# A change to a kernel

A Trainium2 kernel in raw Bass. Each change is traced through the code before it is run; then its result is given, and at the end why.

## The inputs

From the reference program:

~~~python
D_MODEL = 2048
BATCH = 1
SEQ = 512
DEPTH = 1
DEC_BATCH = 8
DEC_SEQ = 1
PAST_LEN = 4096
PAGE_SIZE = 128
D_HG = D_MODEL // 2
D_NSA = D_MODEL - D_HG
HG_DK = 128
HG_DV = 128
HG_HEADS = D_HG // HG_DK
HG_CHUNK = 32
NSA_DH = 64
NSA_HEADS = D_NSA // NSA_DH
NSA_KV_HEADS = 4
NSA_GROUP = NSA_HEADS // NSA_KV_HEADS
KV_DIM = NSA_KV_HEADS * NSA_DH
CMP_L = 32
CMP_D = 16
CMP_R = CMP_L // CMP_D
CMP_HID = 2 * NSA_DH
SLC_L = 64
N_SEL = 16
WINDOW = 512
SLC_QBLK = 16
WIN_QBLK = 128
D_IN = 4 * D_HG + 2 * D_NSA + 6 * KV_DIM + 3 * NSA_HEADS
ALPHA = (2.0 * DEPTH) ** 0.25
BETA = (8.0 * DEPTH) ** -0.25
LN_EPS = 1e-5
RMS_EPS = 1e-6
FORCED_SCORE = 1e4
kernel_name = 'hymba_hgrn2_nsa_decode_step'
_drawn_inputs = setup_inputs
def setup_inputs(seed: int = 0) -> dict:
    key = jax.random.key(seed)
    ks = jax.random.split(key, 16)
    nrm = jax.random.normal
    f32 = jnp.float32
    n_pages = PAST_LEN // PAGE_SIZE
    n_pool = (DEC_BATCH * n_pages * 5) // 4
    win_buf = min(WINDOW, PAST_LEN)
    x_prompt = nrm(ks[0], (BATCH, SEQ, D_MODEL), f32)
    x_sample = nrm(ks[1], (DEC_BATCH, DEC_SEQ, D_MODEL), f32)
    cache_kv = nrm(ks[2], (DEPTH, n_pool, PAGE_SIZE, 4, NSA_KV_HEADS, NSA_DH), f32)
    cache_win = nrm(ks[3], (DEPTH, DEC_BATCH, win_buf, 2, NSA_KV_HEADS, NSA_DH), f32)
    state_hgrn = 0.5 * nrm(ks[4], (DEPTH, DEC_BATCH, HG_HEADS, HG_DK, HG_DV), f32)
    page_table = jax.random.permutation(ks[5], n_pool)[:DEC_BATCH * n_pages].reshape(DEC_BATCH, n_pages).astype(jnp.int32)
    w_in = nrm(ks[6], (DEPTH, D_MODEL, D_IN), f32) * D_MODEL ** -0.5
    hg_lb = nrm(ks[7], (DEPTH + 1, D_HG), f32)
    hg_norm_g = 1.0 + 0.02 * nrm(ks[8], (DEPTH, D_HG), f32)
    cmp_w1 = nrm(ks[9], (DEPTH, 2, CMP_L, NSA_DH, CMP_HID), f32) * (CMP_L * NSA_DH) ** -0.5
    cmp_w2 = nrm(ks[10], (DEPTH, 2, CMP_HID, NSA_DH), f32) * CMP_HID ** -0.5
    cmp_pe = 0.5 * nrm(ks[11], (DEPTH, 2, CMP_L, NSA_DH), f32)
    w_out = nrm(ks[12], (DEPTH, D_MODEL, D_MODEL), f32) * (BETA * D_MODEL ** -0.5)
    ln_g = 1.0 + 0.02 * nrm(ks[13], (DEPTH, D_MODEL), f32)
    ln_b = 0.02 * nrm(ks[14], (DEPTH, D_MODEL), f32)
    return {'x_prompt': x_prompt, 'x_sample': x_sample, 'cache_kv': cache_kv, 'cache_win': cache_win,
            'state_hgrn': state_hgrn, 'page_table': page_table, 'w_in': w_in, 'hg_lb': hg_lb,
            'hg_norm_g': hg_norm_g, 'cmp_w1': cmp_w1, 'cmp_w2': cmp_w2, 'cmp_pe': cmp_pe,
            'w_out': w_out, 'ln_g': ln_g, 'ln_b': ln_b}
def setup_inputs(seed=0):
    import zlib
    import numpy as np
    out = dict(_drawn_inputs(seed))
    spreads = {}
    factors = {'cache_kv': 7.487, 'hg_norm_g': 8.0, 'ln_g': 2.755, 'ln_b': 2.788}
    for name, (base, spread) in spreads.items():
        noise = np.random.default_rng([zlib.crc32(name.encode()), seed]).standard_normal(out[name].shape)
        drawn = base * np.exp(spread * noise) if base else spread * noise
        out[name] = jnp.asarray(drawn.astype(out[name].dtype))
    for name, factor in factors.items():
        out[name] = (out[name] * factor).astype(out[name].dtype)
    return out
~~~

## The kernel

This version passes the check below. Parts that the changes do not touch are left out, as marked.

~~~python
from contextlib import ExitStack
import numpy as np
import concourse.bass as bass
from concourse import mybir
F32 = mybir.dt.float32
I32 = mybir.dt.int32
U32 = mybir.dt.uint32
ALU = mybir.AluOpType
ACT = mybir.ActivationFunctionType
AX_X = mybir.AxisListType.X
P = 128
D = 2048
KT = D // P
# ... lines 14 to 18 left out
HG = 8
# ... lines 20 to 80 left out
def _prompt_constants():
    c = np.zeros((P, L_N), np.float32)
    r = np.arange(P)
    for n, L in enumerate(LEVELS):
        s, t = r[:, None], r[None, :]
        c[:, L_LEV + n * P:L_LEV + (n + 1) * P] = (
            (s // (2 * L) == t // (2 * L)) & (s % (2 * L) < L) & (t % (2 * L) >= L))
    c[:, L_LEV + 7 * P:L_LEV + 8 * P] = np.eye(P)
    c[:, L_RST:L_RST + SEQ] = (np.arange(SEQ) % P != 0)
    for q in range(NQT):
        c[:, L_CM + 32 * q:L_CM + 32 * q + PCMP] = (
            np.arange(PCMP)[None, :] * CD + CL - 1 <= q * P + r[:, None])
    return c
def _semaphores(nc, ctx, prefix=""):
    made = []
    def release():
        nc.clear_and_free_semaphores(made)
        nc.all_engine_barrier()
    def sem(name):
        made.append(nc.alloc_semaphore(prefix + name))
        return made[-1]
    ctx.callback(release)
    return sem
class Leads:
    def __init__(self, *sems):
        self.sems = sems
    def give(self, eng):
        for s in self.sems:
            eng.sem_inc(s, 1)
    def after(self, eng, s, n):
        eng.wait_ge(s, n + any(s is x for x in self.sems))
def hgrn_phase(nc, io, keep):
    const, masks, oT = keep["const"], keep["masks"], keep["oT"]
    cst = lambda a, n: const[:, a:a + n]
    ident, ones = cst(C_ID, P), cst(C_ONE, P)
    with ExitStack() as ctx:
        sb = lambda name, shape, dt=F32: ctx.enter_context(nc.sbuf_tensor(name, shape, dt))
        ps = lambda name, shape: ctx.enter_context(nc.psum_tensor(name, shape, F32))
        sem = _semaphores(nc, ctx)
        xT, w = keep["xT"], keep["w"]
        raw = [sb(n, [P, T]) for n in ("hfT", "hiT", "hqT", "hgT")]
        hf, hi, hq, hg = raw
        lbin = sb("lbin", [P, 2, HG])
        lbx = sb("lbx", [P, 5, HG])
        normg = sb("normg", [P, HG])
        hp = sb("hp", [P, 4])
        en, ep = sb("en", [P, T]), sb("ep", [P, T])
        fT, kT = sb("fT", [P, T]), sb("kT", [P, T])
        logf, A = sb("logf", [P, SEQ]), sb("A", [P, SEQ])
        EA, kd = sb("EA", [P, SEQ]), sb("kd", [P, SEQ])
        qA = sb("qA", [P, SEQ])
        X = [sb(f"X{L}", [P, SEQ]) for L in LEVELS]
        Vn, kdn = sb("Vn", [P, NQT, P]), sb("kdn", [P, NQT, P])
        M, AT = sb("M", [P, NLEV, P]), sb("AT", [P, NQT, P])
        St = sb("St", [P, NQT, P])
        Sold, Snew = sb("Sold", [P, NB, P]), sb("Snew", [P, NB, P])
# ... lines 137 to 143 stand in the diff
        x_in, par_in, pgp_in = [sem(f"x_in{a}") for a in range(8)], sem("par_in"), sem("pgp_in")
        w_first = [sem(f"w_first{a}") for a in range(3)]
        w_in = [sem("w_in0"), sem("w_in1")]
        proj, evac = sem("proj"), sem("evac")
        lb_m, lb_s, lb_e, lb_r = sem("lb_m"), sem("lb_s"), sem("lb_e"), sem("lb_r")
        hp_ready = sem("hp_ready")
        exps, fk, fk1, lf, scan = sem("exps"), sem("fk"), sem("fk1"), sem("lf"), sem("scan")
        dlev, elev, xlev = sem("dlev"), sem("elev"), sem("xlev")
        dlast, elast, kd_r, qa_r = sem("dlast"), sem("elast"), sem("kd_r"), sem("qa_r")
        v_t, v_e, s_t, s_e = sem("v_t"), sem("v_e"), sem("s_t"), sem("s_e")
        v_out, vb_in, kv_r, sf, snew = sem("v_out"), sem("vb_in"), sem("kv_r"), sem("sf"), sem("snew")
        kd_t, kd_e, ds = sem("kd_t"), sem("kd_e"), sem("ds")
        lv, mk, at, st = sem("lv"), sem("mk"), sem("at"), sem("st")
        gs, o_c = sem("gs"), sem("o_c")
        o_p, o_e, sqs, ms, lnm, rs_r = sem("o_p"), sem("o_e"), sem("sqs"), sem("ms"), sem("lnm"), sem("rs_r")
        eg, g1, g2, gg_r, nr, fin = sem("eg"), sem("g1"), sem("g2"), sem("gg_r"), sem("nr"), sem("fin")
        old_in, st_out, new_out = sem("old_in"), sem("st_out"), sem("new_out")
        leads = Leads(st, o_e, lnm, fk, fin, at, st_out, new_out, snew)
        after = leads.after
        block = ctx.enter_context(nc.Block())
        @block.gpsimd
        def _(pool):
            leads.give(pool)
        @block.sync
        def _(sp):
            for a in range(4):
                sp.dma_start(w[0][:, 4 * a:4 * a + 4], io["w_in"][0][:, 4 * a:4 * a + 4]).then_inc(
                    w_first[a] if a < 3 else w_in[0], 16)
                for k in (4 * a, 4 * a + 2):
                    sp.dma_start(xT[:, k:k + 2], io["xT"][:, k:k + 2]).then_inc(x_in[k // 2], 16)
            sp.dma_start(w[1], io["w_in"][1]).then_inc(w_in[1], 16)
            sp.dma_start(lbin[:], io["hg_lb"]).then_inc(par_in, 16)
            sp.dma_start(normg[:], io["norm_g"]).then_inc(par_in, 16)
            sp.dma_start(const[:], io["const"]).then_inc(par_in, 16)
            sp.dma_start(masks[:], io["masks"]).then_inc(par_in, 16)
            sp.dma_start(keep["pgp"][:], io["pages"].rearrange("o (c g) -> (o c) g", g=NPAGE // 2)).then_inc(pgp_in, 16)
            def load(h, js):
                for j in js:
                    after(sp, proj, 4 * h + j - 1)
                    sp.dma_start(w[j % 2], io["w_in"][bass.ds(4 * h + j, 1)]
                                 .rearrange("a p k e -> p (a k) e")).then_inc(w_in[j % 2], 16)
            def load_kept(s):
                after(sp, proj, 4 * HG + s - 1)
                sp.dma_start(w[s % 2], io["w_in"][4 * HG + KV0 + s]).then_inc(w_in[s % 2], 16)
            def states(h, last):
                after(sp, st, 4 * h + 4)
                sp.dma_start(io["hgrn_prompt"][bass.ds(h, 1)].rearrange("a k v -> k (a v)"),
                             St[:, 3, :]).then_inc(st_out, 16)
                after(sp, snew, h + 1)
                sp.dma_start(io["hgrn_sample"][:, bass.ds(h, 1)].rearrange("b a k v -> k (b a) v"),
                             Snew[:]).then_inc(new_out, 16)
                if not last:
                    load_state(h + 1)
            def load_state(h):
                sp.dma_start(Sold[:], io["state"][:, bass.ds(h, 1)]
                             .rearrange("b a k v -> k (b a) v")).then_inc(old_in, 16)
# ... lines 200 to 219 left out
        def _(pe):
            def project(h, j, first, end):
                b = j % 2
                entry = isinstance(h, int) and h == 0 and j == 0
                if first == 0:
                    if not entry:
                        after(pe, w_in[b], 32 * h + 16 * (j // 2 + 1))
                    if not (isinstance(h, int) and 4 * h + j < 2):
                        after(pe, evac, 4 * h + j - 1)
                for k in range(first, end):
                    if entry and k % 4 == 0:
                        after(pe, w_first[k // 4] if k < 12 else w_in[0], 16)
                    if entry and k % 2 == 0:
                        after(pe, x_in[k // 2], 16)
                    for a in range(2):
                        mm = nc.tensor.matmul(pj[b][:, a, 0:TH], w[b][:, k, :], xT[:, k, a * TH:(a + 1) * TH],
                                              start=(k == 0), stop=(k == KT - 1))
                if end == KT:
                    mm.then_inc(proj, 1)
# ... lines 239 to 273 left out
                    after(pe, at, 4 * h + c + 1)
                    nc.tensor.matmul(pO[:, cols], Vn[:, c, :], AT[:, c, :], start=True, stop=(c == 0))
                    if c:
                        after(pe, st, 4 * h + c)
                        after(pe, qa_r, h + 1)
                        nc.tensor.matmul(pO[:, cols], St[:, c - 1, :], qA[:, cols], start=False, stop=True)
                after(pe, st, 4 * h + 4)
                after(pe, snew, h + 1)
                for b in range(NB):
                    mm = nc.tensor.matmul(pM[:, 0, b:b + 1], Snew[:, b, :], hq[:, SEQ + b:SEQ + b + 1],
                                          start=True, stop=True)
                mm.then_inc(o_p, 1)
            def mean_squares(h):
                after(pe, sqs, h + 1)
                after(pe, mk, 4 * h + 4)
                nc.tensor.matmul(lev[:, 0:4, :], ones, sq[:, 0:SEQ], start=True, stop=True)
                nc.tensor.matmul(lev[:, 4, 0:NB], ones, sq[:, SEQ:T], start=True, stop=True).then_inc(ms, 1)
            for j in range(4):
                project(0, j, 0, KT)
            after(pe, par_in, 64)
            with pe.Fori(0, HG - 1) as i:
                project(i + 1, 0, 0, KT)
                turn_values(i)
                project(i + 1, 1, 0, 8)
                turn_decayed(i)
                project(i + 1, 1, 8, KT)
                state_terms(i)
                levels(i, 0)
                project(i + 1, 2, 0, 8)
                levels(i, 1)
                project(i + 1, 2, 8, 12)
                levels(i, 2)
                project(i + 1, 2, 12, KT)
                levels(i, 3)
                project(i + 1, 3, 0, 8)
                outputs(i)
                project(i + 1, 3, 8, KT)
                mean_squares(i)
            h = HG - 1
            project(HG, 0, 0, KT)
            turn_values(h)
            project(HG, 1, 0, 8)
            turn_decayed(h)
            project(HG, 1, 8, KT)
            state_terms(h)
            levels(h, 0)
            project(HG, 2, 0, 4)
            levels(h, 1)
            project(HG, 2, 4, 8)
            levels(h, 2)
            project(HG, 2, 8, 12)
            levels(h, 3)
            project(HG, 2, 12, KT)
            project(HG, 3, 0, 3)
            outputs(h)
# ... lines 329 to 334 stand in the diff
                after(act, proj, 4 * h + j + 1)
                if free:
                    after(act, *free)
                nc.scalar.activation(raw[j][:].rearrange("p (a t) -> p a t", a=2), pj[j % 2][:, :, 0:TH],
                                     ACT.Copy).then_inc(evac, 1)
            def keep_strip(j):
                after(act, proj, 4 * HG + j + 1)
                nc.scalar.activation(keep["old"][:, j].rearrange("p (a t) -> p a t", a=2), pj[j % 2][:, :, 0:TH],
                                     ACT.Copy).then_inc(evac, 1)
            def first(h):
                after(act, evac, 4 * h + 1)
                after(act, fk, h)
                nc.scalar.activation(en[:], hf[:], ACT.Sigmoid)
                nc.scalar.activation(ep[:], hf[:], ACT.Sigmoid, scale=-1.0).then_inc(exps, 1)
                after(act, evac, 4 * h + 4)
                after(act, fin, h)
                nc.scalar.activation(gg[:], hg[:], ACT.Sigmoid).then_inc(eg, 1)
                after(act, fk1, h + 1)
                nc.scalar.activation(logf[:], fT[:, 0:SEQ], ACT.Ln).then_inc(lf, 1)
                after(act, dlast, h + 1)
                nc.scalar.activation(EA[:], A[:], ACT.Exp)
                nc.scalar.activation(kd[:], kd[:], ACT.Exp).then_inc(elast, 1)
                for n in range(7):
                    after(act, dlev, 7 * h + n + 1)
                    nc.scalar.activation(X[n][:], X[n][:], ACT.Exp).then_inc(elev, 1)
            def values(h):
                after(act, v_t, h + 1)
                nc.scalar.activation(Vn[:], pM[:], ACT.Copy).then_inc(v_e, 1)
            def give_values(h):
                after(act, s_e, h + 1)
                nc.scalar.dma_start(io["v_rows"], vrow[:]).then_inc(v_out, 16)
            def take_values(h):
                after(act, v_out, 16 * h + 16)
                after(act, snew, h)
                nc.scalar.dma_start(vB[:], io["v_rows"].unsqueeze(0).to_broadcast([P, NB, P])).then_inc(vb_in, 16)
            def decayed(h):
                after(act, kd_t, h + 1)
                nc.scalar.activation(kdn[:], pM[:], ACT.Copy).then_inc(kd_e, 1)
            def norm(h):
                after(act, ms, h + 1)
                nc.scalar.activation(rs[:, 0:SEQ].rearrange("p (a b) -> p a b", a=4), lev[:, 0:4, :], ACT.Ln,
                                     scale=1.0 / P, bias=const[:, C_EPS:C_EPS + 1]).then_inc(lnm, 1)
                nc.scalar.activation(rs[:, SEQ:T], lev[:, 4, 0:NB], ACT.Ln,
                                     scale=1.0 / P, bias=const[:, C_EPS:C_EPS + 1]).then_inc(lnm, 1)
                after(act, lnm, 2 * h + 2)
                nc.scalar.activation(rs[:], rs[:], ACT.Exp, scale=-0.5).then_inc(rs_r, 1)
            after(act, lb_s, 1)
            nc.scalar.activation(lbx[:, 1:3, :], lbx[:, 1:3, :], ACT.Exp).then_inc(lb_e, 1)
            for j in range(4):
                empty(0, j)
            with act.Fori(0, HG - 1) as i:
                first(i)
                empty(i + 1, 0)
                values(i)
                decayed(i)
# ... lines 390 to 519 left out
    def end(self):
        assert self.k == self.n, self.k
def need(eng, sem, n):
    if n > 0:
        eng.wait_ge(sem, n)
def middle_phase(nc, io, keep):
    const, oT, gS, qS, ngS = (keep[n] for n in ("const", "oT", "gS", "qS", "ngS"))
    xT, w = keep["xT"], keep["w"]
    w1, w2v, hb = keep["w1"], keep["w2v"], keep["hb"]
    ident = const[:, C_ID:C_ID + P]
    STEPS, NU = 2 * G, 1 + 2 * NQT
    SLOTS, LAG_T, LAG_V = STEPS * NU + 3, 2, 3
    OWN = (STEPS - 1) * NU + 2
    HEAD = NKV + 2
    order = [4 * HG + KV0 + s for s in range(NKV)] + [4 * HG + BG0, 4 * HG]
    for i in range(STEPS):
        if i + 1 < STEPS:
            order.append(4 * HG + i + 1)
        order.append(4 * HG + NG0 + i)
    q_strip = lambda i: NKV + 1 if i == 0 else HEAD + 2 * (i - 1)
    ng_strip = lambda i: HEAD + 2 * i + (i + 1 < STEPS)
    share = {}
    for i in range(STEPS):
        if i + 1 < STEPS:
            parts = [(q_strip(i + 1), n) for n in (3, 3, 3, 3, 4)] + [(ng_strip(i), 4)] * 4
        else:
            parts = [(ng_strip(i), 2)] * 8
        done = {}
        for u, (s, n) in enumerate(parts):
            a = done.get(s, 0)
            share[i * NU + u] = (s, a, a + n)
            done[s] = a + n
    with ExitStack() as ctx:
        sb = lambda name, shape, dt=F32: ctx.enter_context(nc.sbuf_tensor(name, shape, dt))
        ps = lambda name, shape: ctx.enter_context(nc.psum_tensor(name, shape, F32))
        sem = _semaphores(nc, ctx, "m_")
        old = keep["old"]
        Kr = sb("Kr", [P, 4, T])
        NV = sb("NV", [P, NQT, NKV * P])
        kvn = sb("kv_new", [NB, NKV * P])
        PT = sb("PT", [P, 2, 2, 13 * P])
        q = [sb(f"mq{n}", [P, T]) for n in range(2)]
        ng = [sb(f"mng{n}", [P, T]) for n in range(2)]
        th = sb("th", [P, T])
        gN = sb("gN", [P, NQT, P])
        kcT, vc = sb("kcT_p", [P, 2, PCMP]), sb("vc_p", [32, KVH * DH])
        cs, cneg = sb("cs", [P, 2, NQT, 32]), sb("cneg", [P, NQT, 32])
        cmx, cden, crd = sb("cmx", [P, 2 * NQT]), sb("cden", [P, 2 * NQT]), sb("crd", [P, 2, NQT])
        pe_in = sb("pe_in", [P, 2, CL // 2])
        mx, nm = [sb(f"mx{n}", [P, 2]) for n in range(2)], [sb(f"nm{n}", [P, 2]) for n in range(2)]
        den, rd = [sb(f"den{n}", [P, 2]) for n in range(2)], [sb(f"rd{n}", [P, 2]) for n in range(4)]
        flat = old[:].rearrange("p s t -> p (s t)")
        Pb = [flat[:, n * 1024:(n + 1) * 1024].rearrange("p (a n) -> p a n", a=2) for n in range(3)]
        PTc = flat[0:32, 3072:4096].rearrange("p (a n) -> p a n", a=2)
        flat = PT[:].rearrange("p b a n -> p (b a n)")
# ... lines 575 to 581 stand in the diff
        turned, copied, new_c, bg_s = sem("turned"), sem("copied"), sem("new_c"), sem("bg_s")
        rows_out, new_out = sem("rows_out"), sem("new_out")
        xc, bias_r = sem("xc"), sem("bias_r")
        hid, hsig, hs_r, kct, kc_r = sem("hid"), sem("hsig"), sem("hs_r"), sem("kct"), sem("kc_r")
        s_p, m_d, m_x, nm_r, p_e = sem("s_p"), sem("m_d"), sem("m_x"), sem("nm_r"), sem("p_e")
        c_w, rd_a, rd_r, sc_r, sc_v, pt = (sem(n) for n in ("c_w", "rd_a", "rd_r", "sc_r", "sc_v", "pt"))
        pe_a, pe_v, pv, th_r, ng_r, fin = sem("pe_a"), sem("pe_v"), sem("pv"), sem("th_r"), sem("ng_r"), sem("fin")
        cn = sem("cn")
        pag_w, pag_t, pag_f, row_r, x_read = sem("pag_w"), sem("pag_t"), sem("pag_f"), sem("row_r"), sem("x_read")
        pagw, pagf = th[0:2 * NB, 0:P].rearrange("p (g s) -> p g s", g=NPAGE // 2), th[:, P:P + 2 * NB]
        row, X1 = keep["row"], keep["X1"]
        block = ctx.enter_context(nc.Block())
        def home(s):
            if s < NKV:
                kind, hp = divmod(s, 2)
                return (Kr[:, (kind - 2) + hp, :] if kind in (2, 4) else
                        old[:, {0: 0, 1: 2, 3: 4, 5: 6}[kind] + hp, :])
            if s == NKV:
                return bgT
            for i in range(STEPS):
                if s == q_strip(i):
                    return q[i % 2][:]
                if s == ng_strip(i):
                    return ng[i % 2][:]
        def bank(s):
            return pS[0] if s < HEAD and s % 2 else pj
        def before(s):
            return s - 2 if s <= HEAD else s - 1
        def unit(U):
            i, u = divmod(U, NU)
            hp, g = divmod(i, G)
            br, qt = (None, None) if u == 0 else divmod(u - 1, NQT)
            return i, hp, g, br, qt
        def blocks(br, par, qt):
            return PT[:, br, par].rearrange("p (b n) -> p b n", n=P)[:, qt:4 * qt + 1:3, :]
        @block.sync
        def _(sp):
            sp.dma_start(pe_in[:], io["pe"]).then_inc(par_in, 16)
            sp.dma_start(w1[:], io["w1"]).then_inc(par_in, 16)
            sp.dma_start(w2v[:], io["w2"]).then_inc(par_in, 16)
            def load(s):
                need(sp, proj, s - 1)
                sp.dma_start(w[s % 2], io["w_in"][order[s]]).then_inc(w_in[s % 2], 16)
            def rows(name, a, n):
                for c in range(NQT):
                    sp.dma_start(io[name][c * P:(c + 1) * P], NV[:, c, a:a + n]).then_inc(rows_out, 16)
            for s in range(6, len(order)):
                load(s)
                if s == 11:
                    sp.wait_ge(copied, 8)
                    rows("kv_prompt", 0, 1024)
                if s == 15:
                    sp.wait_ge(copied, 12)
                    rows("win_prompt", 1024, 512)
                    sp.wait_ge(new_c, 3)
# ... lines 637 to 641 left out
        def _(pe):
            def project(s, a, b):
                if a == 0:
                    need(pe, w_in[s % 2], 16 * (s // 2 - 2))
                    need(pe, evac, before(s) + 1)
                for k in range(a, b):
                    for n in range(2):
                        mm = nc.tensor.matmul(bank(s)[:, n, 0:TH], w[s % 2][:, k, :], xT[:, k, n * TH:(n + 1) * TH],
                                              start=(k == 0), stop=(k == KT - 1))
                if b == KT:
                    mm.then_inc(proj, 1)
                elif s == len(order) - 1:
                    mm.then_inc(x_read, 1)
            def page_rows():
                pe.wait_ge(pag_w, 1)
                nc.tensor.transpose(pS[1][:, 1, 400:400 + 2 * NB], pagw.rearrange("p g s -> p (g s)"),
                                    ident[0:2 * NB, 0:2 * NB]).then_inc(pag_t, 1)
            def turn(s):
                pe.wait_ge(evac, s + 1)
                need(pe, copied, s - 1)
                src, out = home(s), (pT, pO)[s % 2]
                for c in range(NQT):
                    mm = nc.tensor.transpose(out[:, c * P:(c + 1) * P], src[:, c * P:(c + 1) * P], ident)
                if s < NKV:
                    need(pe, new_c, s // 4)
                    mm = nc.tensor.transpose(pS[1][0:NB, 0, (s % 4) * P:(s % 4 + 1) * P], src[:, SEQ:T], ident)
                mm.then_inc(turned, 1)
# ... lines 669 to 689 left out
                mm.then_inc(kct, 1)
            def scores(U):
                i, hp, g, br, qt = unit(U)
                if br is None:
                    pe.wait_ge(evac, q_strip(i) + 1)
                    if U == 0:
                        pe.wait_ge(kc_r, 2)
                if U == 1:
                    pe.wait_ge(new_c, 3)
                need(pe, p_e, U - 1)
                for qr in range(NQT) if br is None else (qt,):
                    for par in range(2):
                        rows = slice(par * DH, (par + 1) * DH)
                        if br is None:
                            out, keys = pS[U % 2][:, par, 32 * qr:32 * qr + PCMP], kcT[rows, hp, :]
                        else:
                            n = (qt + 1) * P
                            out, keys = pS[U % 2][:, par, 0:n], Kr[rows, 2 * br + hp, 0:n]
                        mm = nc.tensor.matmul(out, q[i % 2][rows, qr * P:(qr + 1) * P], keys, start=True, stop=True)
                mm.then_inc(s_p, 1)
            def turn_weights(U, par):
                i, hp, g, br, qt = unit(U)
                if U < OWN:
                    pe.wait_ge(sc_r, 2 * U + par + 1)
                else:
                    pe.wait_ge(sc_v, 2 * (U - OWN) + par + 1)
                if U == 0 and par == 0:
                    pe.wait_ge(copied, NKV)
                    pe.wait_ge(bg_s, 1)
                if par == 0:
                    need(pe, pe_v, U)
                else:
                    pe.wait_ge(pe_a, U + 1)
                if br is None:
                    for qr in range(NQT):
                        mm = nc.tensor.transpose(pT[0:PCMP, qr * P:(qr + 1) * P], cs[:, par, qr, 0:PCMP], ident)
                else:
                    for c in range(qt + 1):
                        mm = nc.tensor.transpose(pT[:, c * P:(c + 1) * P], Pb[U % 3][:, par, c * P:(c + 1) * P], ident)
                mm.then_inc(pt, 1)
            def values(U):
                i, hp, g, br, qt = unit(U)
                pe.wait_ge(pe_a, U + 1)
                pe.wait_ge(pe_v, U + 1)
                if br is None:
                    need(pe, fin, i)
                    for par in range(2):
                        h = 2 * hp + par
                        mm = nc.tensor.matmul(pO[par * DH:(par + 1) * DH, :], vc[0:PCMP, h * DH:(h + 1) * DH],
                                              PTc[0:PCMP, par, :], start=True, stop=False)
                else:
                    for c in range(NQT):
                        for par in range(2):
                            a = ((2 * br + 3) * 2 + hp) * P + par * DH
                            mm = nc.tensor.matmul(pO[par * DH:(par + 1) * DH, c * P:SEQ], NV[:, c, a:a + DH],
# ... lines 745 to 763 stand in the diff
                s, a, b = share.get(t, (0, 0, 0))
                mid = (a + b + 1) // 2
                if mid > a:
                    project(s, a, mid)
                if 0 <= t - LAG_T < STEPS * NU:
                    turn_weights(t - LAG_T, 0)
                if b > mid:
                    project(s, mid, b)
                if 0 <= t - LAG_T < STEPS * NU:
                    turn_weights(t - LAG_T, 1)
                U = t - LAG_V
                if 0 <= U < STEPS * NU and U % NU in (0, NQT, 2 * NQT):
                    values(U)
        @block.scalar
        def _(act):
            def empty(s):
                act.wait_ge(proj, s + 1)
                for i in range(2, STEPS):
                    if s == q_strip(i):
                        act.wait_ge(s_p, NU * (i - 1))
                    if s == ng_strip(i):
                        act.wait_ge(fin, i - 1)
                nc.scalar.activation(home(s).rearrange("p (a t) -> p a t", a=2), bank(s)[:, :, 0:TH],
                                     ACT.Copy).then_inc(evac, 1)
            def gates():
                act.wait_ge(turned, NKV + 1)
                nc.scalar.activation(gN[:].rearrange("p c n -> p (c n)"), pT[:], ACT.Sigmoid).then_inc(bg_s, 1)
                act.wait_ge(evac, NKV + 1)
                for n in range(3):
                    nc.scalar.activation(gS[0:16, n, :], bgT[32 * n:32 * n + 16, SEQ:T], ACT.Sigmoid)
            def hidden():
                act.wait_ge(hid, 2)
                out = pS[1][:, 1, 0:320].rearrange("p (a h n) -> p a h n", a=2, h=KVH + 1)
                for kind in range(2):
                    nc.scalar.activation(sg[:, kind], out[:, kind, 0:KVH, 0:PCMP], ACT.Sigmoid,
                                         bias=hb[:, kind:kind + 1]).then_inc(hsig, 1)
            def exps(U):
                i, hp, g, br, qt = unit(U)
                act.wait_ge(nm_r, U + 1)
                if br is None:
                    nc.scalar.activation(cs[:], cs[:], ACT.Exp, scale=SCALE).then_inc(p_e, 1)
                    return
                need(act, pt, 2 * (U - 2))
                n = (qt + 1) * P
                for par in range(2):
                    ins = nc.scalar.activation(Pb[U % 3][:, par, 0:n], pS[U % 2][:, par, 0:n], ACT.Exp,
                                               bias=nm[U % 2][:, par:par + 1], scale=SCALE,
                                               accum_out=den[U % 2][:, par:par + 1])
                ins.then_inc(p_e, 1)
            def empty_weights(U):
                i, hp, g, br, qt = unit(U)
                act.wait_ge(pt, 2 * U + 1)
                need(act, pv, 3 * (i - 1) + (0 if br is None else br + 1) + 1)
                if br is None:
                    nc.scalar.activation(PTc[0:PCMP, 0, :], pT[0:PCMP, :], ACT.Copy).then_inc(pe_a, 1)
# ... lines 819 to 825 left out
            act.sem_inc(evac, 4)
# ... lines 827 to 832 left out
            for t in range(SLOTS):
# ... lines 834 to 838 left out
                if b == KT:
# ... lines 840 to 844 left out
        def _(pool):
# ... lines 846 to 870 left out
            def page(r):
                if r < CD - 1:
                    pool.wait_ge(x_read, r + 1)
                else:
                    pool.wait_ge(proj, len(order))
                pool.indirect_dma_start(
                    out=X1[:, r, :], out_offset=None, in_=pairs,
                    in_offset=bass.IndirectOffsetOnAxis(ap=row[:, 1, r:r + 1], axis=0)).then_inc(keep["x_in1"][r // 8], 16)
# ... lines 879 to 887 left out
        def _(v):
            V = nc.vector
            cm = keep["masks"][:, L_CM:L_CM + NQT * 32].rearrange("p (q n) -> p q n", q=NQT)
# ... lines 891 to 986 left out
            V.tensor_copy(pagw, keep["pgp"][:].unsqueeze(2).to_broadcast(
                [2 * NB, NPAGE // 2, P // (NPAGE // 2)])).then_inc(pag_w, 1)
            for s in range(NKV):
# ... lines 990 to 998 left out
                if s == 5:
                    V.tensor_copy(keep["ksS"][:], Kr[:, 0:2, SEQ:T])
# ... lines 1001 to 1020 left out
def decode_output_phase(nc, io, keep):
    const, oT, gS, qS, ngS = (keep[n] for n in ("const", "oT", "gS", "qS", "ngS"))
    w1, w2v, hb = (keep[n] for n in ("w1", "w2v", "hb"))
# ... lines 1024 to 1033 left out
    with ExitStack() as ctx:
        sb = lambda name, shape, dt=F32: ctx.enter_context(nc.sbuf_tensor(name, shape, dt))
        ps = lambda name, shape: ctx.enter_context(nc.psum_tensor(name, shape, F32))
        sem = _semaphores(nc, ctx, "d_")
        X = [sb("Xr0", [P, CD, 2 * KVH * DH]), keep["X1"]]
# ... lines 1039 to 1061 left out
        row = keep["row"]
        pages = pg[0:KVH, 0:NB * NPAGE].bitcast(I32)
        tb = [ps(f"dtb{n}", [P, 512]) for n in range(2)]
        pH = [ps(f"dpH{n}", [P, 512]) for n in range(2)]
        pK, pO = ps("dpK", [P, 512]), ps("dpO", [P, 512])
        pS = ps("dpS", [P, 1024])
# ... lines 1068 to 1079 left out
        x_in = [[sem("x_in0a"), sem("x_in0b")], keep["x_in1"]]
# ... lines 1081 to 1096 left out
        block = ctx.enter_context(nc.Block())
# ... lines 1098 to 1146 left out
        def program(eng, do):
            for p, g in PASSES:
                for n in range(NS):
                    do["product"](p, g, n)
                    then = following(p, g)
                    if n < 8 and then:
                        do["turn"](*then, n)
# ... lines 1154 to 1255 left out
        def _(pe):
# ... lines 1257 to 1260 left out
            def turn(g, b, u):
                k, half = g % 2, half_of(g)
                a, hp, jg = u % 2, u // 2 % 2, u // 4
                if u % 4 == 0:
                    pe.wait_ge(x_in[half][jg], 128 * b + 128)
                bank = free((g, b, u))
                for j in range(4):
                    mm = nc.tensor.transpose(tb[bank][:, j * P:(j + 1) * P],
                                             X[half][:, 2 * (4 * jg + j) + a, (2 * k + hp) * P:(2 * k + hp + 1) * P],
                                             ident)
                mm.then_inc(tr[bank], 1)
# ... lines 1272 to 1293 left out
            def output(i, k):
# ... lines 1295 to 1301 left out
                mm = nc.tensor.matmul(pH[i % 2][:], oT[:, k, t * P:(t + 1) * P], wo[c % 2][:, k, :],
                                      start=(k == 0), stop=(k == KT - 1))
                if k == KT - 1:
                    mm.then_inc(mm_r, 1)
            def output_rows(i):
# ... lines 1307 to 1309 left out
                for k in range(KT):
                    q = k % NQ4
                    mm = nc.tensor.matmul(pS[32 * q:32 * q + NB, 0:512], oT[:, k, SEQ:T], wo[n][:, k, :],
                                          start=(k < NQ4), stop=(k >= KT - NQ4))
# ... lines 1314 to 1440 left out
            for u in range(8):
                turn(0, 0, u)
            nc.tensor.matmul(pH[1][0:RS, 0:3 * NB], const[0:R, C_SEL:C_SEL + RS], gS[:].rearrange("p n b -> p (n b)"),
                             start=True, stop=True).then_inc(gp, 1)
            program(pe, {
                "product": product, "turn": turn, "end": lambda p, g: None, "second": second, "scores": scores,
# ... lines 1447 to 1451 left out
            for i in range(2 * NQT + 1, 4 * NQT):
# ... lines 1453 to 1459 left out
                for k in range(KT):
# ... lines 1461 to 1498 left out
        def _(act):
# ... lines 1500 to 1534 left out
            program(act, {
                "product": lambda p, g, n: None, "turn": lambda g, b, u: empty(nc.scalar, g, b, u), "end": end,
# ... lines 1537 to 1547 left out
        def _(v):
# ... lines 1549 to 1594 left out
            def turned(b):
# ... lines 1596 to 1600 left out
                v.sem_inc(ev[bank], 1)
# ... lines 1602 to 1640 left out
            def quarter(q, empty_quarter):
                def do(b):
# ... lines 1643 to 1646 left out
                    else:
# ... lines 1648 to 1650 left out
                        V.tensor_copy(KgT[:, :, NSLC - 1:NSLC], keep["ksS"][:, :, b:b + 1]).then_inc(kn_r, 1)
# ... lines 1652 to 1666 left out
            def chosen_turned(b):
# ... lines 1668 to 1672 left out
                v.sem_inc(ev[bank], 1)
            def newest_turned(b):
# ... lines 1675 to 1678 left out
                v.sem_inc(ev[bank], 1)
# ... lines 1680 to 1697 left out
            def done(b):
# ... lines 1699 to 1708 left out
                v.sem_inc(ev[bank], 1)
# ... lines 1710 to 1747 left out
            r3 = rb[:].rearrange("p b (g a) -> p (b g) a", a=2)
            for a in range(2):
                ins = V.tensor_scalar(r3[:, :, a:a + 1], pages.unsqueeze(2), float(PAGE), float(SL * a),
                                      ALU.mult, ALU.add)
            ins.then_inc(rb_r, 1)
            v.wait_ge(rb_r, 1)
            v.wait_ge(seam, 2)
            v.wait_ge(init, 7)
            program(v, {
                "product": lambda p, g, n: None, "turn": lambda g, b, u: empty(V, g, b, u), "end": end,
                "second": second, "queries": queries, "scores": scores, "weights": weights, "turned": turned,
                "sums": sums, "first": first, "values": values, "acc": weigh, "slots": slots, "bases": bases,
                "rows": rows, "SCORES": chosen_scores, "WSCORES": newest_scores, "TURNED": chosen_turned,
                "WTURNED": newest_turned, "SCALE": chosen_scaled,
                "WSCALE": newest_scaled, "SUM": add_up, "DONE": done, **quarters()})
            v.wait_ge(gb_in, 16)
            for i in range(2 * NQT + 1, 3 * NQT):
                add(i)
            add_rows(0)
            for t in range(2):
                add(3 * NQT + t)
                norm(t, t, P)
            add_rows(1)
            add(3 * NQT + 2)
            norm(2, 2, P)
            add_rows(2)
            add_rows(3)
            norm(3, NQT, NB)
            add(3 * NQT + 3)
            norm(4, 3, P)
def build(nc, io):
    with ExitStack() as ctx:
        def tile(stack, name, shape, dt=F32):
            keep[name] = stack.enter_context(nc.sbuf_tensor(name, shape, dt))
            return keep[name]
        keep = {}
        io["v_rows"] = nc.dram_tensor("v_rows", (NB, P), F32, kind="Internal").ap()
        tile(ctx, "const", [P, C_N])
        tile(ctx, "oT", [P, KT, T])
        tile(ctx, "gS", [16, 3, NB])
        tile(ctx, "qS", [P, NQ, NB])
        tile(ctx, "ngS", [P, NG, NB])
        tile(ctx, "w1", [P, 2, CL // 2, 2 * DH])
        tile(ctx, "w2v", [P, 2, DH])
        tile(ctx, "hb", [P, 2])
        tile(ctx, "pgp", [2 * NB, NPAGE // 2], I32)
        tile(ctx, "row", [P, 2 * NB, CD], I32)
        tile(ctx, "ksS", [P, 2, NB])
        tile(ctx, "xT", [P, KT, T])
        keep["X1"] = keep["xT"][:].rearrange("p k t -> p (k t)")[:, 0:CD * 2 * KVH * DH].rearrange(
            "p (r e) -> p r e", r=CD)
        keep["x_in1"] = [nc.alloc_semaphore(f"x_in1_kept{n}") for n in range(2)]
        ctx.callback(lambda: nc.clear_and_free_semaphores(keep["x_in1"]))
        with ExitStack() as early:
            tile(early, "masks", [P, L_N])
# ... lines 1803 to 1808 stand in the diff
def _columns():
    d = np.arange(P)
    hq0, hf0, hi0, hg0, nq0 = (n * HG * P for n in range(5))
    kv0 = nq0 + KVH * G * DH
    bg0 = kv0 + 6 * KVH * DH
    ng0 = bg0 + NW
    strips = [c + h * P + d for h in range(HG) for c in (hf0, hi0, hq0, hg0)]
    own = [((2 * hp + d // DH) * G + g) * DH + d % DH for hp in range(2) for g in range(G)]
    strips += [nq0 + o for o in own]
    strips += [kv0 + s * P + d for s in range(NKV)]
    strips += [ng0 + o for o in own]
    strips.append(np.where(d % 32 < KVH * G, np.minimum(bg0 + d // 32 * KVH * G + d % 32, bg0 + NW - 1), -1))
    return strips, own
def kernel(x_prompt, x_sample, cache_kv, cache_win, state_hgrn, page_table, w_in, hg_lb, hg_norm_g,
           cmp_w1, cmp_w2, cmp_pe, w_out, ln_g, ln_b):
    import concourse.bacc as bacc
    from concourse.bass_utils import run_bass_kernel_spmd
    f = lambda a: np.asarray(a)
    x = np.concatenate([f(x_prompt)[0], f(x_sample)[:, 0]], 0)
    strips, own = _columns()
    wi = f(w_in)[0].reshape(KT, P, -1)
    wi = np.concatenate([wi, np.zeros((KT, P, 1), np.float32)], 2)
    ws = np.stack([wi[:, :, s].transpose(1, 0, 2) for s in strips])
    rows = np.concatenate([np.arange(HG * P)] + [HG * P + o for o in own])
    wo = f(w_out)[0][rows].reshape(KT, P, 4, 512).transpose(2, 1, 0, 3)
    arrays = {
        "const": _constants(),
        "masks": _prompt_constants(),
        "xT": x.T.reshape(KT, P, T).transpose(1, 0, 2),
        "x": x,
        "w_in": ws,
        "hg_lb": f(hg_lb).reshape(2, HG, P).transpose(2, 0, 1),
        "norm_g": f(hg_norm_g)[0].reshape(HG, P).T,
        "state": f(state_hgrn)[0],
        "cache": f(cache_kv)[0].reshape(-1, PAGE, 4 * KVH * DH),
        "win": f(cache_win)[0].reshape(NB, WIN, 2 * KVH * DH),
        "pages": f(page_table).reshape(1, NB * NPAGE),
        "w1": f(cmp_w1)[0].reshape(2, CL // 2, 2 * DH, 2 * DH).transpose(2, 0, 1, 3),
        "w2": f(cmp_w2)[0].transpose(1, 0, 2),
        "pe": f(cmp_pe)[0].reshape(2, CL // 2, 2 * DH).transpose(2, 0, 1),
        "w_out": wo,
        "ln": np.concatenate([f(ln_g), f(ln_b)], 0),
    }
    outs = {
        "y": (T, D), "kv_prompt": (SEQ, 4 * KVH * DH), "win_prompt": (SEQ, 2 * KVH * DH),
        "hgrn_prompt": (HG, P, P), "kv_sample": (NB, 4 * KVH * DH), "win_sample": (NB, WIN, 2 * KVH * DH),
        "hgrn_sample": (NB, HG, P, P),
    }
    nc = bacc.Bacc("TRN2", target_bir_lowering=False, num_devices=1)
    arrays = {n: np.ascontiguousarray(a) for n, a in arrays.items()}
    io = {n: nc.dram_tensor("d_" + n, a.shape, mybir.dt.from_np(a.dtype), kind="ExternalInput").ap()
          for n, a in arrays.items()}
    io |= {n: nc.dram_tensor("d_" + n, s, F32, kind="ExternalOutput").ap() for n, s in outs.items()}
    io["new_rows"] = nc.dram_tensor("new_rows", (NB, 6 * KVH * DH), F32, kind="Internal").ap()
    build(nc, io)
# ... lines 1864 to 1870 left out
~~~

## The check

Each version is built for the chip and then run in the instruction-level simulator with its race detector on. The run must end, and the outputs must be finite and agree with the reference within bounds. A version can fail by a data race, a semaphore race, a deadlock, NaN or inf, wrong values, a read of memory that it has not written, or a refusal by the build. The simulator fills memory that was never written with NaN and refuses most reads of bytes that still belong to an earlier tile.

## Change 1, to the kernel above

~~~diff
--- before.py
+++ after.py
@@ -137,7 +137,7 @@
         vrow = sb("vrow", [NB, P])
         vB = sb("vB", [P, NB, P])
         osb, sq, rs, gg = sb("osb", [P, T]), sb("sq", [P, T]), sb("rs", [P, T]), sb("gg", [P, T])
-        pj = [ps(f"pj{n}", [P, 2, 512]) for n in range(2)]
+        pj = [keep["pj0"], ps("pj1", [P, 2, 512])]
         lev = ps("lev", [P, NLEV, P])
         pO = ps("pO", [P, 512])
         pM = ps("pM", [P, NQT, P])
@@ -329,6 +329,7 @@
             project(HG, 3, 3, 8)
             mean_squares(h)
             project(HG, 3, 8, KT)
+            project(HG + 1, 0, 0, KT)
         @block.scalar
         def _(act):
             def empty(h, j, free=None):
@@ -575,7 +576,7 @@
         sg, hs = (flat[:, a:a + 8 * PCMP].rearrange("p (a h n) -> p a h n", a=2, h=KVH) for a in (2560, 2816))
         bgT = flat[:, 3072:3072 + T]
         XT = flat[:, 0:2 * (KVH + 1) * CD // 2 * PSUB].rearrange("p (a h j n) -> p a h j n", a=2, h=KVH + 1, j=CD // 2)
-        pj = ps("mpj", [P, 2, 512])
+        pj = keep["pj0"]
         pS = [ps(f"mpS{n}", [P, 2, 512]) for n in range(2)]
         pT, pO = ps("mpT", [P, 512]), ps("mpO", [P, 512])
         w_in, par_in, proj, evac = [sem("w_in0"), sem("w_in1")], sem("par_in"), sem("proj"), sem("evac")
@@ -745,19 +746,20 @@
                                                   PT[:, br, par, 4 * c * P:(3 * c + 4) * P],
                                                   start=False, stop=(br == 1 and c == NQT - 1))
                 mm.then_inc(pv, 1)
-            pe.sem_inc(proj, 4)
+            pe.sem_inc(proj, 5)
+            page_rows()
+            for k in range(3):
+                turn(k)
             for s in range(4, HEAD):
-                project(s, 0, KT // 2)
-                if s == 4:
-                    page_rows()
-                    for k in range(3):
-                        turn(k)
+                if s > 4:
+                    project(s, 0, KT // 2)
                 turn(s - 1)
                 if s in (7, 8):
                     hidden(s - 7)
                 if s == 10:
                     compressed()
-                project(s, KT // 2, KT)
+                if s > 4:
+                    project(s, KT // 2, KT)
             for t in range(SLOTS):
                 if t < STEPS * NU:
                     scores(t)
@@ -1803,6 +1805,7 @@
             strips = tile(early, "strips", [P, 2, KT, P])
             keep["w"] = [strips[:, n] for n in range(2)]
             tile(early, "old", [P, 8, T])
+            keep["pj0"] = early.enter_context(nc.psum_tensor("pj0", [P, 2, 512], F32))
             hgrn_phase(nc, io, keep)
             middle_phase(nc, io, keep)
         decode_output_phase(nc, io, keep)
~~~

### Trace

1. The diff, hunk by hunk.
 - hgrn `pj`: `pj[0]` becomes `keep["pj0"]`, and `pj1` stays local. PSUM only.
 - hgrn PE tail: adds `project(HG + 1, 0, 0, KT)`. It touches `w[0]`, `xT`, `pj[0]`, `w_in[0]`, `evac` and `proj`.
 - middle `pj`: becomes `keep["pj0"]` in place of `mpj`.
 - middle PE head: `pe.sem_inc(proj, 5)` in place of 4. `page_rows()` and `turn(0..2)` move ahead of the loop, and both halves of `project(4)` go.
 - `build`: `keep["pj0"]` is allocated on `early` as [P, 2, 512] F32, before `hgrn_phase`.

2. PSUM space. `pj0` takes 2 x 2 KiB per partition, or 2 banks. In hgrn, `pj0` 2, `pj1` 2, `pO` 1 and `pM` (NQT=4 times 128 columns) 1 make 6. `lev` is [P, NLEV, P], and the layout with `L_LEV + 7 * P` as the eye suggests 8 blocks, or 2 banks. That makes 8, as before. In middle, `pj0` 2, `pS` 4, `pT` 1 and `pO` 1 make 8. `early` closes before `decode_output_phase`, whose printed tensors are `tb` 2, `pH` 2, `pK` 1, `pO` 1 and `pS` 2, again 8. At no point are `mpj` and `pj0` both held. Space closes.

3. Is the kept bank pair intact between the phases? `pj0` is entered on `early`, outside the `ctx` of either phase, so it stays allocated until both finish. The middle reads it under the same handle through `bank(4)`: 4 < HEAD but 4 % 2 is 0, so `pj`. No tensor is allocated over it, so no other tile can claim those bytes.

4. The new projection's weight wait. With h=9, j=0: b=0, and `entry` is False. `after(pe, w_in[b], 32 * h + 16 * (j // 2 + 1))` is 288+16 = 304. The loads into `w[0]` are: the split first strip, whose last piece alone counts on `w_in[0]` (16); then j=2 of head 0; then two for each of heads 1 to 7. That is 16 loads, 256. Kept strips 0, 2 and 4 add 48, giving 304. The wait of (HG,2) is 256+32 = 288, which is 18 loads, so the 19th is exactly kept strip 4.

5. Is kept strip 4 really loaded inside hgrn? The calls of `load_kept` are in left-out lines. The middle's loads begin with `for s in range(6, len(order))`, and its wait `16 * (s // 2 - 2)` is 0 for s=4 and s=5 and 16 for s=6. So the passing kernel has strips 4 and 5 in `w` from the earlier phase, and the printed loader for them increments `w_in[s % 2]`. `load_kept(4)` waits `proj` at 4*8+3 = 35, reached after (HG,2), the last reader of `w[0]`. It needs nothing from the new projection. `load_kept(5)` waits 36, reached by (HG,3). No cycle shows.

6. Could 304 be met before the data has landed? DMA engines finish separately, and two in-flight DMAs on one semaphore can fill each other's counts. Here the load of strip 4 is issued only after `proj` 35, itself after PE waited `w_in[0]` at 288. So only one transfer counts on `w_in[0]` at that time, and 304 needs all 16 of its increments. Closed.

7. Are the weights the right ones? `load_kept(4)` takes `io["w_in"][4 * HG + KV0 + 4]`, and `order[4]` is `4 * HG + KV0 + 4`. `xT` still holds the inputs; within hgrn and middle its alias `X1` is written only in `page(r)`, after `x_read` or the final `proj`. The matmul loop has the same order, halves `TH` and flags (`start=(k == 0)`) as the middle's.
 The split over a=0,1 places each group in its own bank of `pj0`. No second start falls inside a group.

8. Is `pj[0]` free for the new write? `after(pe, evac, 4 * h + j - 1)` is 35. Evacuation number 35 is index 34, `keep_strip(2)`, which reads `pj[0]`. The previous wait, for (HG,3), was 34, covering `pj[1]`. ACT may still run `keep_strip(3)` on `pj[1]` during the new matmuls, but that is another bank pair. `keep_strip(2)` waits `proj` 35 only, so it cannot depend on the new work. No bank conflict.

9. `proj` becomes 37 in hgrn. Do any printed waits misread it? All are `wait_ge`, the highest printed being 36 (`load_kept(5)` and `keep_strip(3)`). Extra counts harm none.

10. The last increment, 37, has no printed waiter. Is it ordered with the clear in `release`? The stack pops `nc.Block()` first, then the tensors, then `release`, which clears and runs `all_engine_barrier()`. The PE increment sits on the matmul itself, and the Trainium skill's PSUM page says such updates fire on completion while a drain waits for an idle engine. What the block exit emits is not printed. `keep_strip(3)` gives `evac` 36, and the highest printed wait, the new one, is 35; an engine-owned tail increment of this kind is therefore already among the printed lines. The residual doubt rests only on the block's exit.

11. Middle counts. `pe.sem_inc(proj, 5)` stands for strips 0 to 4. ACT `empty(4)` waits `proj` 5 and copies `pj` to `home(4)`, which is `Kr[:, 0, :]`. The PE write of those bytes belongs to the previous block, so the ordering is the phase boundary of step 10. SP `load(6)` waits 5 and overwrites `w[0]`; its last reader is the moved projection, across the same boundary. `load(7)` waits 6, given by `project(5)`. The final value remains `len(order)`: 5 plus one for each of strips 5 onward, so `pool.wait_ge(proj, len(order))` holds.

12. Bank reuse in the middle. `project(5)` writes `pS[0]` after `evac` 4. `project(6)` writes `pj` after `before(6) + 1` = 5, which is `empty(4)` complete. So strip 4 is read before it is overwritten. `turn(4)`, in the trip s=5, waits `evac` 5 and reads `Kr`.

13. Do the moved `page_rows` and turns lose something they leaned on? `page_rows` waits `pag_w` 1, set by DVE's copy of `pgp`. The removed first half `project(4, 0, KT // 2)` incremented nothing: b was not KT, and s was not the last strip. So DVE cannot have depended on it. `turn(0)` waits `evac` 1, from `act.sem_inc(evac, 4)`; `turn(2)` needs `copied` 1, which follows `turn(0)`. `turn(3)` in trip s=4 needs `copied` 2. The second half of `project(4)` gave only `proj` 5, now supplied at the start.

14. Do moved PE writes meet a reader in PSUM? `page_rows` writes `pS[1][:, 1, 400:416]`, and the turns write `pS[1]` bank 0 plus `pT`/`pO`. That sequence keeps its order, and the `copied` and `new_c` waits are unchanged. ACT reading `pj0` for strip 4 may overlap these turns, but in other banks. `project(5)` in `pS[0]` is separate too.
 `compressed()` is partly left out, but it already ran at s=10 between two halves of a projection into `pj`.

15. Weighing. The riskiest new access is the middle's read of `pj0`, written by the previous block. The handle on `early` keeps the bytes, `after(pe, w_in[b], ...)` at 304 and `evac` at 35 guard the write, and the phase boundary orders the read. The counts 5, 37 and `len(order)` agree, and the allocation stays at 8 banks. The remaining doubt is in the left-out load calls and the unseen block exit. The forecast is that the version passes.

Verdict before the run: it passes the check (chance of passing: 90 in 100).

### Result

The version passed the check.

## Why change 1 passed

A near version read memory that it had not written, or went out of bounds:

~~~text
RuntimeError: Attempt to read data for psum tensor mpj (id: 6) accessed memory that's potentially conflicting with
  - pj0 (line 118, 
~~~

From that version to this one:

~~~diff
--- before.py
+++ after.py
@@ -138,5 +138,5 @@
         vB = sb("vB", [P, NB, P])
         osb, sq, rs, gg = sb("osb", [P, T]), sb("sq", [P, T]), sb("rs", [P, T]), sb("gg", [P, T])
-        pj = [ps(f"pj{n}", [P, 2, 512]) for n in range(2)]
+        pj = [keep["pj0"], ps("pj1", [P, 2, 512])]
         lev = ps("lev", [P, NLEV, P])
         pO = ps("pO", [P, 512])
@@ -577,5 +577,5 @@
         bgT = flat[:, 3072:3072 + T]
         XT = flat[:, 0:2 * (KVH + 1) * CD // 2 * PSUB].rearrange("p (a h j n) -> p a h j n", a=2, h=KVH + 1, j=CD // 2)
-        pj = ps("mpj", [P, 2, 512])
+        pj = keep["pj0"]
         pS = [ps(f"mpS{n}", [P, 2, 512]) for n in range(2)]
         pT, pO = ps("mpT", [P, 512]), ps("mpO", [P, 512])
@@ -1806,4 +1806,5 @@
             keep["w"] = [strips[:, n] for n in range(2)]
             tile(early, "old", [P, 8, T])
+            keep["pj0"] = early.enter_context(nc.psum_tensor("pj0", [P, 2, 512], F32))
             hgrn_phase(nc, io, keep)
             middle_phase(nc, io, keep)
~~~

The easiest place to break was the handover. The last `project(HG + 1, 0, 0, KT)` of hgrn leaves strip 4 in PSUM, and `empty(4)` in the next phase reads it. That read goes through `bank(4)`, hence `pj = keep["pj0"]`. `keep["pj0"]` is entered on `early` and written in hgrn as `pj[0]`, so writer and reader use one live tensor.

The near version lacks exactly those three lines. There hgrn allocated its own `pj0` and middle allocated `mpj`, whose first reader no longer has a middle write before it. The message names a read of `mpj` on memory that conflicts with `pj0`: the bytes still counted as the earlier tensor's. The reading instruction is not named; `empty(4)` is likely. The deciding rule comes from the check and the message: the simulator refuses most reads, through another tensor, of bytes that still belong to an earlier one.

The counts also close in the code. The projection waits `w_in[0]` 304, the nineteenth load, and `evac` 35, which is `keep_strip(2)`, the last reader of `pj[0]`. `pe.sem_inc(proj, 5)` stands in for strips 0 to 4, so `empty(4)`, `load(6)` and the final `len(order)` hold. `project(6)` rewrites the banks only after `evac` 5. No run on a chip is shown.

The trace in hindsight. The forecast was right. Step 3 decided it: `pj0` on `early` outlives both phases and is read "under the same handle". Steps 4, 8, 11 and 12 add the counts; recounted, 304, 35, 5 and 5 stand. 

Step 2 rested on a guess for `NLEV`, step 5 on left-out `load_kept` calls, step 10 on the unseen block exit, and step 14 on partly hidden `compressed()`. The pass settles for this build and simulator that the banks fit, strip 4 is loaded, and the handover and the unwaited increment to 37 are accepted. It settles nothing about the chip.

To carry over. When a result produced in one phase is first read in the next, check that one allocation spans both phases and both use that tensor, not a new one at the same bytes. Then recount the weight, evacuation and seeded semaphore values around the moved work.
